# A change to a kernel

A Trainium2 kernel in raw Bass. Each change is traced through the code before it is run; then its result is given, and at the end why.

## The inputs

From the reference program:

~~~python
D_MODEL = 1024
BATCH = 1
SEQ = 512
DEPTH = 1
DEC_BATCH = 1
DEC_SEQ = 64
PAST_LEN = 512
CHUNK = 64
N_META = 16
QBLOCK = 128
EPS = 1e-6
D_SSM = 2 * D_MODEL
SSM_HEAD_DIM = 64
SSM_HEADS = D_SSM // SSM_HEAD_DIM
SSM_GROUPS = 8
SSM_HPG = SSM_HEADS // SSM_GROUPS
D_STATE = 128
CONV_W = 4
D_CONV = D_SSM + 2 * SSM_GROUPS * D_STATE
ATTN_HEADS = 16
ATTN_HEAD_DIM = 64
D_ATTN = ATTN_HEADS * ATTN_HEAD_DIM
D_FF = 2816
OFF_XBC = D_SSM
OFF_DT = OFF_XBC + D_CONV
OFF_Q = OFF_DT + SSM_HEADS
OFF_K = OFF_Q + D_ATTN
OFF_V = OFF_K + D_ATTN
OFF_F = OFF_V + D_ATTN
OFF_GS = OFF_F + ATTN_HEADS
OFF_GA = OFF_GS + D_MODEL
D_IN_PROJ = OFF_GA + D_MODEL
kernel_name = 'fox_ssd_gated_hybrid_stream'
~~~

The reference program's inputs, by name, type and shape:

~~~text
x_prompt: float32 [1, 512, 1024]
x_sample: float32 [1, 64, 1024]
cache_k: float32 [1, 1, 512, 16, 64]
cache_v: float32 [1, 1, 512, 16, 64]
cache_logf: float32 [1, 1, 512, 16]
state_ssm: float32 [1, 1, 32, 64, 128]
state_conv: float32 [1, 1, 3, 4096]
meta_tokens: float32 [16, 1024]
norm_ffn1: float32 [1, 1024]
ffn1_w_in: float32 [1, 1024, 5632]
ffn1_w_out: float32 [1, 2816, 1024]
norm_mix: float32 [1, 1024]
w_in: float32 [1, 1024, 11312]
conv_w: float32 [1, 4, 4096]
conv_b: float32 [1, 4096]
dt_bias: float32 [1, 32]
a_log: float32 [1, 32]
d_skip: float32 [1, 32]
f_bias: float32 [1, 16]
ssm_norm: float32 [1, 2048]
w_br_ssm: float32 [1, 2048, 1024]
w_br_attn: float32 [1, 1024, 1024]
w_out: float32 [1, 1024, 1024]
norm_ffn2: float32 [1, 1024]
ffn2_w_in: float32 [1, 1024, 5632]
ffn2_w_out: float32 [1, 2816, 1024]
norm_final: float32 [1024]
~~~

## The kernel

This version passes the check below. Parts that the changes do not touch are left out, as marked.

~~~python
from contextlib import ExitStack, contextmanager
import concourse.bass as bass
from concourse import mybir
F32 = mybir.dt.float32
F32R = mybir.dt.float32r
BF16 = mybir.dt.bfloat16
ALU = mybir.AluOpType
ACT = mybir.ActivationFunctionType
AX = mybir.AxisListType
P = 128
D = 1024
SAMPLE = 64
META = 16
SEQ = 512
PROMPT = META + SEQ
TOK = SAMPLE + PROMPT
PAST = 512
KT = D // P
# ... lines 19 to 21 left out
SSM_HEADS = 32
# ... lines 23 to 28 left out
OFF_Q = OFF_DT + SSM_HEADS
OFF_K = OFF_Q + D
OFF_V = OFF_K + D
OFF_F = OFF_V + D
OFF_GS = OFF_F + HEADS
OFF_GA = OFF_GS + D
# ... lines 35 to 38 left out
TILES = 5
# ... lines 40 to 42 left out
PC_CONVW, PC_CONVB, PC_NORM, PC_SSMN, PC_STATE, PC_END = 0, 128, 160, 192, 208, 304
# ... lines 44 to 51 left out
DENSE = TOK - META
DENSE_ROWS = [128, 128, 128, 128, DENSE - 512]
# ... lines 54 to 59 left out
    def up(self, k=1):
        self.n += k
        return self()
# ... lines 63 to 82 left out
PRIMED = 2
# ... lines 84 to 88 left out
OUTS = {"z": TILES, "v": TILES, "x": 2, "bc": 2, "q0": 1, "q1": 1, "k": 2, "gate": 2}
# ... lines 90 to 93 left out
JOBS = 4 * TILES
# ... lines 95 to 102 left out
QUARTERS = {1: [(0, 0), (0, 2), (0, 3), (0, 5)], 2: [(0, 2), (0, 5), (1, 0), (1, 2)], TILES: [(0, 2), (1, 2), (2, 2), (3, 2)]}
# ... lines 104 to 129 left out
def ssd_window(duos, g):
    before = {6: [("rows", 1, 0)] * (g == 0)}
    within = {
        0: some(conv_steps(g, 2, 0, (None, None, None, 1, 3, 6)) + conv_steps(g, 3, 0, (7, 10, 14, 18, 22, None))) + ((20, ("prep", g)),),
        1: some(conv_steps(g, 3, 0, (None,) * 5 + (6,))) + ((12, ("cst", g)), ),
        2: ((6, ("s1", g, 0)), (16, ("s1b", g, 0))),
        3: ((0, ("s1", g, 1)), (3, ("s2", g, 0)), (16, ("s1b", g, 1))),
        4: ((0, ("s1", g, 2)), (2, ("s2q", g, 0)), (3, ("s2", g, 1)), (16, ("s1b", g, 2)), (23, ("s2q", g, 1))),
# ... lines 138 to 144 stand in the diff
        within[6] += conv_steps(1, 0, 0, (9, 11, 13, 16, 18, 20))
        within[7] += conv_steps(1, 1, 0, (6, 10, 12, 14, 16, 20))
        within[8] += some(conv_steps(1, 2, 0, (6, 10, 16, None, None, None)))
    order = []
    for at, piece in enumerate(pieces(duos)):
# ... lines 150 to 163 left out
    at = [step[1:3] for step in order].index((0, 2))
# ... lines 165 to 167 left out
    for at, piece in enumerate(pieces(range(DUOS, DUOS + GATE_DUOS))):
# ... lines 169 to 203 left out
def lin_bank(n, t, first=False):
    if first and n == 0:
# ... lines 206 to 214 left out
    before = PAST if t == 0 else t * P - SAMPLE
    return before, before + ROWS[t]
def key_blocks(t):
    return TILES if t == 0 else t + 1
def fox_ssd_hybrid_kernel(nc, x_prompt, x_sample, cache_k, cache_v, cache_logf, state_ssm, state_conv,
                          meta_tokens, norm_ffn1, ffn1_w_in, ffn1_w_out, norm_mix, w_in, conv_w, conv_b,
                          dt_bias, a_log, d_skip, f_bias, ssm_norm, w_br_ssm, w_br_attn, w_out, norm_ffn2,
# ... lines 222 to 225 left out
    with ctx:
        def sb(name, shape, dt=F32, scope=ctx):
            return scope.enter_context(nc.sbuf_tensor(name, shape, dt))
        def sem(name):
            return ctx.enter_context(nc.semaphore(name))
# ... lines 231 to 233 left out
        acs_rows = nc.dram_tensor("acs_rows", [SSM_HEADS, TOK], F32).ap()
# ... lines 235 to 242 left out
        ones = sb("ones", [P, P])
# ... lines 244 to 248 left out
        dsk = sb("dsk", [P, SSM_HEADS])
        tokt = sb("tokt", [P, TILES, P])
        scanm = sb("scanm", [48, TOK])
        epsb = sb("epsb", [P, 1])
        rcol = sb("rcol", [P, 16])
        ps = ctx.enter_context(nc.psum_tensor("ps", [P, 8 * BANK], F32))
        passed, met = sem("passed"), sem("met")
        def bank(b, n, rows=P, at=0):
            return ps[0:rows, b * BANK + at:b * BANK + at + n]
# ... lines 258 to 265 left out
        FFN_BUFFERS = {"h": ([P, KT], F32), "xbh": ([P, KT], F32R), "xbl": ([P, KT], F32R),
                       "act": ([P], F32), "full": ([P, 2], F32), "rs": ([P], F32), "ss": ([P], F32)}
        def ffn_buffers(scope, tag, names, tok):
            return {n: sb(n + tag, FFN_BUFFERS[n][0] + [tok], FFN_BUFFERS[n][1], scope) for n in names}
        with ExitStack() as s:
            F1 = ffn_buffers(s, "1", ("h", "xbh", "xbl", "act", "rs", "full", "ss"), TOK)
            xin = sb("xin", [P, TILES, D], F32, s)
            prow = sb("prow", [P, 3, P], F32, s)
        with ExitStack() as s:
# ... lines 275 to 287 left out
            lft = sb("lft", [P, TILES, 64], F32, s)
        with ExitStack() as s:
# ... lines 290 to 293 left out
            vt = sb("vt", [P, TILES, 256], F32, s)
# ... lines 295 to 297 left out
            dec = sb("dec", [P, 4, TILES], F32, s)
# ... lines 299 to 301 left out
            zs = sb("zs", [P, 2, TILES, 256], F32, s)
# ... lines 303 to 306 left out
            with ExitStack() as g:
# ... lines 308 to 316 left out
                yg = sb("yg", [P, TILES, 256], F32, g)
# ... lines 318 to 324 left out
            with ExitStack() as g:
                bias = sb("bias", [P, 2, PAST + P + PROMPT], F32, g)
                p0 = sb("p0", [P, PAST + P], F32, g)
                pp = sb("pp", [P, 2, TOK], F32, g)
                pt = sb("pt", [P, 2, TILES * P], F32, g)
                kcr = pt[:, :, :].rearrange("p a b -> p (a b)")[:, 0:PAST * 2].rearrange("p (a c) -> p a c", a=4)
                otok = sb("otok", [P, TILES, 256], F32, g)
                ktok = sb("ktok", [P, TILES, 256], F32, g)
# ... lines 333 to 339 left out
            xul = sb("xul", [P, KT, TOK], F32R, s)
        with ExitStack() as s:
            G2 = ffn_buffers(s, "2", ("xbh", "full", "act", "rs", "ss"), DENSE)
            sb("gates_behind_heads", [P, 1178], F32, s)
            gates = sb("gates", [P, 2 * KT, DENSE], F32, s)
# ... lines 345 to 351 stand in the diff
        cleared = sem("cleared")
        lin_out, act_free, dve_free = sem("lin_out"), sem("act_free"), sem("dve_free")
        gated, full_ready, xhi_ready, x_ready = sem("gated"), sem("full_ready"), sem("xhi_ready"), sem("x_ready")
        sq_ready, sq_used, ss_ready, ss_summed = sem("sq_ready"), sem("sq_used"), sem("ss_ready"), sem("ss_summed")
        root_ready, rs_ready, a_ready, sc_ready = sem("root_ready"), sem("rs_ready"), sem("a_ready"), sem("sc_ready")
        hi_part = sem("hi_part")
        rsb_T, rsb_ready = sem("rsb_T"), sem("rsb_ready")
        h_out, h_back = sem("h_out"), [sem("h_back%d" % n) for n in range(KT // 2)]
        dch, ach, gch = sem("dch"), sem("ach"), sem("gch")
        t_pool, t_dve, t_act, t_pe, t_in, t_out = (sem("t_" + n) for n in ("pool", "dve", "act", "pe", "in", "out"))
        heads_left, ssd_left = sem("heads_left"), sem("ssd_left")
        z_used, hist_ready = sem("z_used"), sem("hist_ready")
        tap0_ready, taps_done, tanh_ready, cv_done = sem("tap0_ready"), sem("taps_done"), sem("tanh_ready"), sem("cv_done")
        brow_in, sraw_in, sraw_T, sini_ready = sem("brow_in"), sem("sraw_in"), sem("sraw_T"), sem("sini_ready")
        dec_ready, cst_T, cst_ready, cst_out = sem("dec_ready"), sem("cst_T"), sem("cst_ready"), sem("cst_out")
        xb_T, xb_ready, cb_ready, cbm_ready = sem("xb_T"), sem("xb_ready"), sem("cb_ready"), sem("cbm_ready")
        seg_ready, e_ready, m_ready, xd_ready = sem("seg_ready"), sem("e_ready"), sem("m_ready"), sem("xd_ready")
        st_ready, s_ready, yo_ready, yd_ready = sem("st_ready"), sem("s_ready"), sem("yo_ready"), sem("yd_ready")
        y_used, yg_ready, sq_done, rv_ready = sem("y_used"), sem("yg_ready"), sem("sq_done"), sem("rv_ready")
        rt_ready, yn_ready, yT_T, yT_ready, yT_out = (sem(n) for n in ("rt_ready", "yn_ready", "yT_T", "yT_ready", "yT_out"))
        st_sample = sem("st_sample")
        sf_T, sto_ready, sto_out = sem("sf_T"), sem("sto_ready"), sem("sto_out")
        kc_in, vc_in, kc_T, kc_ready = sem("kc_in"), sem("vc_in"), sem("kc_T"), sem("kc_ready")
        ktok_T, ktok_ready, k_out, v_out = sem("ktok_T"), sem("ktok_ready"), sem("k_out"), sem("v_out")
        bias_in = [sem("bias_in0"), sem("bias_in1")]
        qk_ready, s_free, p_ready, p_T = (sem(n) for n in ("qk_ready", "s_free", "p_ready", "p_T"))
        pt_ready, pv_ready, o_ready, pz_ready = sem("pt_ready"), sem("pv_ready"), sem("o_ready"), sem("pz_ready")
        o_T, oT_ready, oT_out = sem("o_T"), sem("oT_ready"), sem("oT_out")
        stage_in = [sem("stage_in0"), sem("stage_in1")]
        fin_T, fin_ready, y_out = sem("fin_T"), sem("fin_ready"), sem("y_out")
        def rows_of(w):
            return w[0].rearrange("(k p) n -> p k n", p=P)
        win1, wout1, winp = rows_of(ffn1_w_in), rows_of(ffn1_w_out), rows_of(w_in)
# ... lines 385 to 396 left out
        def _(sp):
            st = Stream()
            def load(slot, parts):
                sp.wait_ge(split_done, st.duo(PRIMED - 1))
                for dst, src in parts:
                    sp.dma_start(dst, src).then_inc(raw_ready[slot], 16)
                st.duo.up()
                st.uses[slot].up()
            def r(slot, k0, k1, c0, c1):
                return raw[:, slot, k0:k1, c0:c1]
            def wide(s, w, c):
                load(s, [(r(s, 0, 4, 0, 256), w[:, 0:4, bass.ds(c, 256)]),
                         (r(s, 4, KT, 0, 256), w[:, 4:KT, bass.ds(c, 256)])])
# ... lines 410 to 426 stand in the diff
                if n >= DUOS:
                    i, n = i + 1, n - DUOS
                kind, s, g = MID[n], MID_SLOT[n], n // 3
                if kind == "z":
                    wide(s, winp, i * 512 + g * 256)
# ... lines 432 to 447 left out
            def load_bias(i, hh):
                b, hd = hh % 2, i * 4 + hh
                for q in range(2):
                    sp.dma_start(bias[64 * q:64 * q + 64, b, 0:PAST + P],
                                 bias0_rows[bass.ds(hd, 1), q, :].to_broadcast([64, PAST + P])).then_inc(bias_in[b], 16)
                sp.dma_start(bias[:, b, PAST + P:], biasp_rows[bass.ds(hd, 1), :].to_broadcast([P, PROMPT]))\
                    .then_inc(bias_in[b], 16)
            def store_rows(to_sample, to_prompt, c, src, s):
                to_s = to_sample[0, 0].rearrange("t h d -> t (h d)")[:, bass.ds(c, 256)]
                to_p = to_prompt[0, 0].rearrange("t h d -> t (h d)")[:, bass.ds(c, 256)]
                sp.dma_start(to_s, src[0:64, 0, :]).then_inc(s, 16)
                sp.dma_start(to_p[0:64], src[64:128, 0, :]).then_inc(s, 16)
                sp.dma_start(to_p[64:448].rearrange("(t p) c -> p t c", p=P), src[:, 1:4, :]).then_inc(s, 16)
                sp.dma_start(to_p[448:528], src[0:80, 4, :]).then_inc(s, 16)
            def mid(now, steps):
                for step in flat(steps):
# ... lines 464 to 492 left out
                    elif kind == "cst":
                        sp.wait_ge(cst_ready, i * 2 + (PRIMED + g + 1))
                        for k, dst in enumerate((conv_sample[0, 0], conv_prompt[0, 0])):
                            for c0, n, off in ((0, 256, i * 512 + 256 * g), (256, P, i * 256 + (D_SSM + P * g)),
                                               (384, P, i * 256 + (D_SSM + D + P * g))):
                                sp.dma_start(dst[:, bass.ds(off, n)], cst[:, k, c0:c0 + n]).then_inc(cst_out, 16)
                    elif kind == "s4":
# ... lines 500 to 503 left out
                        for k, dst in enumerate((ssm_sample, ssm_prompt)):
                            sp.dma_start(state_rows(dst, i * 2 + g), sto[:, 2 * k:2 * k + 2, :]).then_inc(sto_out, 16)
# ... lines 506 to 533 left out
            for i in range(3):
                mid(i, LOOP_STEPS)
            mid(3, LAST_STEPS)
            load_late(GATE_DUOS + 3)
            for w in (wbs[:, 0:KT], wbs[:, KT:2 * KT], wo):
                with looped(sp, 2, st.all(), [2, 1, 1, 0, 0, 0]) as i:
# ... lines 540 to 553 stand in the diff
            def link(ins):
                ins.then_inc(gch, 1)
                pool.wait_ge(gch, chain.up())
# ... lines 557 to 570 stand in the diff
            link(pool.memset(negmask[:, :, :], 0.0))
            link(pool.affine_select(out=negmask[:, :, :], in_=negmask[:, :, :], compare_op=ALU.is_ge,
                                    fill=-NEG, base=0, pattern=[[0, 2], [-1, P]], channel_multiplier=1))
            link(pool.memset(negmask[0:64, 0, 64:80], 0.0))
            link(pool.memset(mask01[:, :, :], 1.0))
# ... lines 576 to 582 left out
            pool.wait_ge(dve_free, PRIMED + 3 * KT)
            pool.dma_start(h_spill, F1["h"][:, :, :].rearrange("p k t -> p (k t)")).then_inc(h_out, 16)
            for dst, src in ((clf[:, :, :], cache_logf[0, 0].rearrange("(a p) h -> p a h", p=P)),
# ... lines 586 to 588 left out
                pool.dma_start(dst, src).then_inc(t_in, 16)
# ... lines 590 to 595 left out
            def split_quarter(slot, c, cols, other):
# ... lines 597 to 606 left out
                k = slice(2 * c, 2 * c + 2)
# ... lines 608 to 611 left out
            def mid(now, steps):
                for step in flat(steps):
# ... lines 614 to 635 left out
                    elif kind == "s1":
# ... lines 637 to 642 left out
                        for dst, src in ((xd, tokt[0:m, t, bass.ds(hs + 32, 4)]), (xdd, tokt[0:m, t, bass.ds(hs + 64, 4)]),
                                         (xsk, dsk[0:m, bass.ds(hs, 4)])):
                            last = pool.tensor_tensor(dst[0:m, b, :].rearrange("p (h c) -> p h c", h=4), xv,
                                                      src.unsqueeze(2).to_broadcast([m, 4, HD]), ALU.mult)
# ... lines 647 to 651 left out
                    elif kind == "stage":
                        pool.wait_ge(heads_left, 4 + g)
                        settle()
                        k0, k1 = ((0, 3), (3, KT))[g]
                        to = 0
                        for c0, c1 in KEPT:
# ... lines 658 to 663 stand in the diff
            link(pool.memset(qz[:, :, :], 0.0))
            for i in range(3):
                mid(i, LOOP_STEPS)
            mid(3, LAST_STEPS)
            n = X_MIX + KT
            for src, t0 in ((os_spill, 0), (os_spill, KT)):
                with looped(pool, 4, [], []) as i:
                    for b in range(2):
# ... lines 672 to 674 left out
                        for c0, c1 in KEPT:
                            pool.dma_start(G2["full"][:, b, to:to + c1 - c0],
                                           src[bass.ds(i * 2 + (t0 + b), 1), :, c0:c1].rearrange("o p t -> p (o t)"))\
# ... lines 678 to 687 left out
        def _(act):
            st = Stream()
            chain, full, roots, scaled = Count(), Count(), Count(), Count()
# ... lines 691 to 700 left out
            def split_quarter(slot, c, free_at, cols):
# ... lines 702 to 704 left out
                k = slice(2 * c, 2 * c + 2)
# ... lines 706 to 710 left out
            def square(m):
                if m >= 3:
                    act.wait_ge(sq_used, roots.n * (KT - 1) + m - 2)
                dst = G["ss"][:, :] if m == 0 else G["full"][:, m % 2, :]
                act.activation(dst, G["h"][:, m, :], ACT.Square).then_inc(sq_ready, 1)
            def root(b):
                act.wait_ge(ss_summed, roots.up())
                act.activation(in_quarters(G["rs"][:, :]), spare(b, half), ACT.Sqrt, scale=1.0 / D, bias=epsb[:, 0:1])\
                    .then_inc(root_ready, 1)
            def upper_g(dst, m, which, src):
                act.activation(dst[:, m, 0:2 * half], src, ACT.Copy, scale=par[:, PC_NORM + KT * which + m:PC_NORM + KT * which + m + 1])\
                    .then_inc(xhi_ready, 1)
            def ffn(slots, hh, b, last=False):
                def gate_duo(i, n):
                    st.out.up(2)
                    act.wait_ge(a_ready, full(PRIMED + 1))
                    act.activation(G["act"][:, :], G["act"][:, :], ACT.Silu).then_inc(gated, 1)
                    act.wait_ge(full_ready, full(PRIMED + 1))
                    act.activation(hh[:, bass.ds(i * 2 + n, 1), 0:2 * half], G["full"][:, n:n + 1, :], ACT.Copy).then_inc(xhi_ready, 1)
                    full.up()
                for t0, nt in THIRDS:
                    if t0 == 0:
                        split(1 - slots[0], st.out())
# ... lines 734 to 739 left out
                        split(slots[0], st.out(2))
# ... lines 741 to 745 left out
                    with looped(act, nt // 2 - (t0 == 0), st.all() + [full], [2, 1, 1, 4, 0, 0, 2]) as i:
                        for n, s in enumerate(slots):
                            if t0 == 0:
                                split(slots[1 - n] if n else slots[1], st.out())
# ... lines 750 to 752 left out
                            gate_duo(i + (t0 == 0), n)
                    if t0 + nt < FF // P:
                        with looped(act, 2, st.all(), [2, 1, 1, 4, 0, 0]) as i:
                            for s in slots:
# ... lines 757 to 759 left out
                    else:
                        for n, s in enumerate(slots * 2):
# ... lines 762 to 764 left out
                            for u in range(2):
                                st.out.up()
                                m = 2 * n + u
                                act.wait_ge(dve_free, PRIMED + st.dve(2 * KT + m + 1))
                                if not last:
                                    upper_g(xuh, m, NORM_MIX, G["h"][:, m, :])
                                square(m)
                        st.dve.up(3 * KT)
            G = F1
            for dst, src in (
                    (prow[:, 0, :], conv_w[0].rearrange("j (t c) -> (j t) c", c=P)),
                    (prow[0:32, 1, :], conv_b[0].rearrange("(t c) -> t c", c=P)),
                    (prow[32:40, 1, :], norm_ffn1[0].rearrange("(t c) -> t c", c=P)),
                    (prow[40:48, 1, :], norm_mix[0].rearrange("(t c) -> t c", c=P)),
# ... lines 779 to 787 stand in the diff
            act.activation(wh[:, 0], raw[:, 0], ACT.Copy).then_inc(hi_ready, 1)
            act.wait_ge(par_T, 1)
            act.activation(par[:, :], bank(3, PC_END), ACT.Copy).then_inc(par_ready, 1)
            act.wait_ge(par_ready, 1)
            act.mul(parh[:, :], par[:, 0:PC_NORM], 0.5).then_inc(par_ready, 1)
            for f in range(KT):
                act.wait_ge(lin_out, f + 1)
                upper_g(xah, f, NORM_FFN1, bank(4 + 2 * (f % 2), TOK))
                act.activation(G["h"][:, f, :], bank(4 + 2 * (f % 2), TOK), ACT.Copy).then_inc(act_free, 1)
            act.wait_ge(act_free, KT)
            ffn((0, 1), F1["xbh"], 0)
            split(1, st.out())
            st.duo.up()
            act.wait_ge(ss_summed, roots.up())
            act.activation(rcol[:, 0:4], bank(7, 4, at=504), ACT.Sqrt, scale=1.0 / D, bias=epsb[:, 0:1])
            act.activation(rcol[0:80, 4:5], bank(7, 1, 80, at=508), ACT.Sqrt, scale=1.0 / D, bias=epsb[0:80, 0:1]).then_inc(root_ready, 1)
# ... lines 804 to 808 left out
            def stage(i, n):
                k = n - 1
                if 0 <= k < JOBS:
# ... lines 812 to 816 left out
                    act.activation(pt[:, k % 2, :].rearrange("p (b q) -> p b q", b=TILES)[:, 0:nb, 0:m],
                                   bank(6, TILES * P).rearrange("p (b q) -> p b q", b=TILES)[:, 0:nb, 0:m],
                                   ACT.Copy).then_inc(pt_ready, 1)
                if n < JOBS:
# ... lines 821 to 825 left out
                    act.activation(scores(t), scores(t), ACT.Exp, scale=-1.0, bias=mx[0:m, n % 4:n % 4 + 1],
                                   accum_out=rsum[0:m, n % 4:n % 4 + 1]).then_inc(p_ready, 1)
            def mid(now, steps):
                for step in flat(steps):
# ... lines 830 to 834 left out
                    elif kind == "lin":
# ... lines 836 to 839 left out
                        if k == "z":
                            zb = (g + t) % 2
                            act.wait_ge(z_used, i * 10 + (PRIMED + 5 * g + t - 1))
                            if steps is FIRST_STEPS:
                                act.wait_ge(rs_ready, roots())
                                act.activation(zt[0:m, zb, :], bank(b, 256, m), ACT.Tanh, scale=rcol[0:m, 8 + t:9 + t])
                                act.activation(zr[0:m, zb, :], bank(b, 256, m), ACT.Copy, scale=rcol[0:m, t:t + 1]).then_inc(act_free, 1)
                            else:
                                act.activation(zt[0:m, zb, :], bank(b, 256, m), ACT.Tanh, scale=0.5)
# ... lines 849 to 859 left out
                        elif k in ("q0", "q1"):
                            p = int(k == "q1")
                            act.activation(in_halves(qz[0:HD, 2 * p, :]), halves(b)[0:HD], ACT.Copy, scale=-SCALE)
                            act.activation(in_halves(qz[HD:P, 2 * p + 1, :]), halves(b)[HD:P], ACT.Copy, scale=-SCALE).then_inc(act_free, 1)
                        elif k == "gate":
                            out = gates[:, 2 * (n - DUOS) + t, :]
                            act.activation(out[:, 0:SAMPLE], bank(b, SAMPLE), ACT.Tanh, scale=0.5)
                            act.activation(out[:, SAMPLE:HALF - META], bank(b, HALF - SAMPLE - META, at=SAMPLE + META), ACT.Tanh, scale=0.5)
                            act.activation(out[:, HALF - META:], bank(b + 1, HALF), ACT.Tanh, scale=0.5).then_inc(act_free, 1)
# ... lines 869 to 879 left out
                    elif kind == "t1a":
# ... lines 881 to 883 left out
                        act.activation(tb[:, :], tb[:, :], ACT.Ln, bias=ones[0:48, 0:1]).then_inc(t_act, 1)
# ... lines 885 to 888 left out
                    elif kind == "t4":
                        act.wait_ge(t_pe, 2)
                        tk = bank(6, TILES * P).rearrange("p (t c) -> p t c", t=TILES)
                        act.activation(tokt[:, 0:4, :], tk[:, 0:4, :], ACT.Copy)
                        act.activation(tokt[0:80, 4, :], tk[0:80, 4, :], ACT.Copy)
                        lt = bank(4, TILES * 64).rearrange("p (t c) -> p t c", t=TILES)
# ... lines 895 to 905 left out
                    elif kind == "tap0":
# ... lines 907 to 911 left out
                        act.activation(cvt[:, j % 2, :], xp[:, j, 0:CO], ACT.Identity, scale=parh[:, bass.ds(col, 1)],
                                       bias=parh[:, bass.ds(col + PC_CONVB, 1)]).then_inc(tap0_ready, 1)
# ... lines 914 to 939 left out
                    elif kind == "s3a":
                        act.wait_ge(rv_ready, i * 2 + (g + 1))
                        act.activation(ssq[:, 0:4], ssq[:, 0:4], ACT.Sqrt)
                        act.activation(ssq[0:80, 4:5], ssq[0:80, 4:5], ACT.Sqrt).then_inc(rt_ready, 1)
                    elif kind == "s3":
                        for j, b in enumerate((6, 4)):
# ... lines 946 to 948 left out
                            act.activation(yT[:, j, :], bank(b, TOK), ACT.Copy,
                                           scale=par[:, bass.ds(i * 4 + (PC_SSMN + 2 * g + j), 1)]).then_inc(yT_ready, 1)
                    elif kind == "s4":
# ... lines 952 to 955 left out
                    elif kind == "enter":
                        act.wait_ge(ssd_left, i + 1)
                        for n in range(3):
                            act.wait_ge(ktok_T, i * 3 + (n + 1))
                            m, t1 = ROWS[2 * n], min(2 * n + 2, TILES)
# ... lines 961 to 979 left out
            G, half = G2, DENSE // 2
            stage = [Count(1), Count(1)]
            def x_upper(dst, k, b):
# ... lines 983 to 985 left out
                act.activation(dst[:, bass.ds(k, 1), 0:2 * half], G["full"][:, b:b + 1, :], ACT.Copy).then_inc(xhi_ready, 1)
            for part, dst in enumerate((xah, G["xbh"], xah)):
                act.wait_ge(lin_out, st.out())
                loads = part < 2
                with looped(act, 2, st.all() + stage, [2, 1, 1, 4, 0, 4] + [2 * loads, 2 * loads]) as i:
                    for n, s in enumerate((1, 0)):
                        split(1 - s, st.out())
                        st.duo.up()
                        for u in range(2):
# ... lines 995 to 997 left out
                            if loads:
                                x_upper(dst, m, u)
                            else:
                                act.wait_ge(dve_free, PRIMED + st.dve())
                                act.activation(dst[:, bass.ds(m, 1), 0:2 * half], G["h"][:, bass.ds(m, 1), :], ACT.Copy).then_inc(xhi_ready, 1)
            for n, s in enumerate((1, 0, 1, 0)):
                split(1 - s, st.out())
                st.duo.up()
                for u in range(2):
                    st.out.up()
                    st.dve.up()
                    m = 2 * n + u
                    act.wait_ge(dve_free, PRIMED + st.dve())
# ... lines 1011 to 1020 stand in the diff
                act.activation(G["full"][:, f % 2, :], G["h"][:, f, :], ACT.Copy,
                               scale=par[:, PC_NORM + KT * NORM_FINAL + f:PC_NORM + KT * NORM_FINAL + f + 1]).then_inc(sc_ready, 1)
        @block.vector
        def _(dve):
            st = Stream()
            chain, full, xhi, nsplit = Count(), Count(), Count(), Count()
            half = HALF
            for s in (split_done, dve_free, a_ready, full_ready, taps_done, cv_done, seg_ready, cbm_ready, m_ready, s_ready, y_used, yg_ready, s_free):
# ... lines 1029 to 1036 left out
            def x_lower(dst, k, src, hi):
                dve.wait_ge(xhi_ready, xhi.up())
                dve.tensor_tensor(dst[:, bass.ds(k, 1), 0:2 * half], src, hi[:, bass.ds(k, 1), 0:2 * half].bitcast(F32), ALU.subtract)\
                    .then_inc(x_ready, 1)
            def lower_g(dst, hi, m, which):
                dve.wait_ge(xhi_ready, xhi.up())
                dve.scalar_tensor_tensor(out=dst[:, m, 0:2 * half], in0=G["h"][:, m, :],
                                         scalar=par[:, PC_NORM + KT * which + m:PC_NORM + KT * which + m + 1],
                                         in1=hi[:, m, 0:2 * half].bitcast(F32), op0=ALU.mult, op1=ALU.subtract).then_inc(x_ready, 1)
            def gather(m):
# ... lines 1047 to 1049 left out
                if m > 1:
                    dve.wait_ge(sq_used, roots.n * (KT - 1) + m - 1)
                ins = dve.tensor_tensor(G["ss"][:, :], G["ss"][:, :], G["full"][:, m % 2, :], ALU.add)
                ins.then_inc(sq_used, 1)
                if m == KT - 1:
                    dve.wait_ge(sq_used, roots.n * (KT - 1) + m)
                    dve.sem_inc(ss_ready, 1)
            def inverse():
                dve.wait_ge(root_ready, roots.up())
                dve.reciprocal(G["rs"][:, :], G["rs"][:, :]).then_inc(rs_ready, 1)
                dve.wait_ge(rs_ready, roots())
            def add_to_h(m, b, again):
                dve.wait_ge(lin_out, st.out.up())
                if again:
                    dve.wait_ge(dve_free, st.dve(PRIMED + 1 - KT))
                hm = in_halves(G["h"][:, bass.ds(m, 1), :].rearrange("p o t -> p (o t)"))
                dve.scalar_tensor_tensor(out=hm, in0=halves(b, half=half), scalar=0.5, in1=hm, op0=ALU.mult, op1=ALU.add)\
                    .then_inc(dve_free, 1)
                st.dve.up()
            def ffn(slots, hh, hl, last=False):
                def gate_duo(i, n):
                    rs = in_halves(G["rs"][:, :])
                    dve.wait_ge(lin_out, st.out.up())
                    dve.tensor_tensor(in_halves(G["act"][:, :]), halves(4 * n, half=half), rs, ALU.mult).then_inc(a_ready, 1)
                    dve.wait_ge(lin_out, st.out.up())
                    link(dve.tensor_tensor(in_halves(G["full"][:, n, :]), halves(4 * n + 2, half=half), rs, ALU.mult))
                    dve.wait_ge(gated, hid.up())
                    dve.tensor_tensor(G["full"][:, n, :], G["full"][:, n, :], G["act"][:, :], ALU.mult).then_inc(full_ready, 1)
                    full.up()
                    dve.wait_ge(full_ready, full(PRIMED))
                    x_lower(hl, i * 2 + n, G["full"][:, n:n + 1, :], hh)
# ... lines 1081 to 1084 left out
                for t0, nt in THIRDS:
                    if t0 == 0:
                        next_split(1 - slots[0])
# ... lines 1088 to 1090 left out
                        next_split(slots[0])
# ... lines 1092 to 1094 left out
                    with looped(dve, nt // 2 - (t0 == 0), st.all() + [full, xhi, nsplit, hid, chain], [2, 1, 1, 4, 0, 0, 2, 2, 2, 2, 2]) as i:
                        for n, s in enumerate(slots):
                            next_split((slots[1 - n] if n else slots[1]) if t0 == 0 else 1 - s)
                            gate_duo(i + (t0 == 0), n)
                    if t0 + nt < FF // P:
                        with looped(dve, 2, st.all() + [nsplit], [2, 1, 1, 4, 0, 4, 2]) as i:
                            for n, s in enumerate(slots):
                                next_split(1 - s)
                                for u in range(2):
                                    add_to_h(i * 4 + (2 * n + u), 2 * (2 * n + u), t0 > 0)
                        continue
                    for n, s in enumerate(slots * 2):
# ... lines 1107 to 1115 left out
                    if not last:
                        dve.wait_ge(dve_free, st.dve(PRIMED))
                        lower_g(xul, xuh, KT - 1, NORM_MIX)
                    gather(KT - 1)
            roots, hid, squares, hparts = Count(), Count(), Count(), Count()
            dve.wait_ge(consts, 2)
            G = F1
# ... lines 1123 to 1127 left out
            ffn((0, 1), F1["xbh"], F1["xbl"])
# ... lines 1129 to 1131 left out
            dve.wait_ge(root_ready, roots.up())
            dve.reciprocal(rcol[:, 0:4], rcol[:, 0:4])
            link(dve.reciprocal(rcol[0:80, 4:5], rcol[0:80, 4:5]))
            dve.tensor_scalar(rcol[:, 8:12], rcol[:, 0:4], 0.5, None, ALU.mult)
            dve.tensor_scalar(rcol[0:80, 12:13], rcol[0:80, 4:5], 0.5, None, ALU.mult).then_inc(rs_ready, 1)
# ... lines 1137 to 1160 left out
            def mid(now, steps):
                for step in flat(steps):
# ... lines 1163 to 1257 left out
                    elif kind == "s1b":
# ... lines 1259 to 1265 left out
                        dve.tensor_tensor(mb[0:m, tau % 2, :, 0:m], eb[0:m, :, 0:m],
                                          cbm[0:m, 0:m].unsqueeze(1).to_broadcast([m, 4, m]), ALU.mult).then_inc(m_ready, 1)
# ... lines 1268 to 1326 left out
            G = G2
            dve.wait_ge(split_done, PRIMED + SPLITS_MIX + 4 * DUOS + GATE_DUOS)
            dve.wait_ge(act_free, KT + 1 + 4 * MID_OUTS + GATE_OUTS)
            for part, (hi, lo) in enumerate(((xah, xal), (G["xbh"], G["xbl"]), (xah, xal))):
                with looped(dve, 2, [nsplit, xhi, st.out, st.dve, chain], [2, 4, 4, 4, 4 * (part in (1, 2))]) as i:
                    for n, s in enumerate((1, 0)):
                        split(1 - s)
                        for u in range(2):
                            m, b = i * 4 + (2 * n + u), 2 * (2 * n + u)
                            if part < 2:
                                x_lower(lo, m, G["full"][:, u:u + 1, :], hi)
                            dve.wait_ge(lin_out, st.out.up())
                            hm = in_halves(G["h"][:, bass.ds(m, 1), :].rearrange("p o t -> p (o t)"))
                            gt = in_halves(gates[:, bass.ds(m + 8 * (part > 0), 1), :].rearrange("p o t -> p (o t)"))
                            to = hm if part == 0 else in_halves(G["act"][:, :])
                            if part:
                                dve.wait_ge(dve_free, st.dve(PRIMED))
# ... lines 1344 to 1347 left out
                            ins.then_inc(dve_free, 1)
                            st.dve.up()
                            if part == 2:
                                dve.wait_ge(dve_free, st.dve(PRIMED))
                                x_lower(lo, m, G["h"][:, bass.ds(m, 1), :], hi)
            for n, s in enumerate((1, 0, 1, 0)):
                split(1 - s)
                for u in range(2):
# ... lines 1356 to 1359 left out
                    if m:
                        lower_g(G["xbl"], G["xbh"], m - 1, NORM_FFN2)
                        gather(m - 1)
            dve.wait_ge(dve_free, st.dve(PRIMED))
            lower_g(G["xbl"], G["xbh"], KT - 1, NORM_FFN2)
            gather(KT - 1)
            ffn((1, 0), xah, xal, last=True)
            dve.wait_ge(root_ready, roots.up())
            dve.reciprocal(rcol[:, 0:4], rcol[:, 0:4])
            dve.reciprocal(rcol[0:64, 4:5], rcol[0:64, 4:5]).then_inc(rs_ready, 1)
            dve.wait_ge(rs_ready, roots())
            for f in range(KT):
                dve.wait_ge(fin_T, PRIMED + f + 1)
                pv = bank(2 * (f % 4), TILES * P).rearrange("p (t c) -> p t c", t=TILES)
                dve.tensor_tensor(ytok[:, 0:4, f * P:(f + 1) * P], pv[:, 0:4, :],
                                  rcol[:, 0:4].unsqueeze(2).to_broadcast([P, 4, P]), ALU.mult)
                dve.tensor_scalar(ytok[0:64, 4, f * P:(f + 1) * P], pv[0:64, 4, :], rcol[0:64, 4:5], None, ALU.mult).then_inc(fin_ready, 1)
        @block.tensor
        def _(pe):
            st = Stream()
            xr, full, hid, roots = Count(), Count(), Count(), Count()
# ... lines 1381 to 1410 left out
            def sum_squares(b):
                pe.wait_ge(ss_ready, roots.up())
                for a in range(4):
                    ins = pe.matmul(bank(b + a, half // 2, at=half), ones[:, :], G["ss"][:, a * half // 2:(a + 1) * half // 2],
                                    start=True, stop=True)
                ins.then_inc(ss_summed, 1)
            def ffn(slots, xh, xl, hh, hl, sums, opening=lambda at: None):
                def gate_duo(s, n, tiles_after=None, a_between=lambda at: None, b_between=lambda at: None):
                    duo_split()
                    pe.wait_ge(dve_free, st.dve(PRIMED - 2 * (n == 0)))
                    pe.wait_ge(a_ready, hid(PRIMED - 1))
                    hid.up()
                    unit(s, 0, xh, xl, KT, 4 * n, tiles_after=tiles_after, between=a_between)
                    pe.wait_ge(full_ready, full(PRIMED - 1))
                    unit(s, 1, xh, xl, KT, 4 * n + 2, between=b_between)
                    full.up()
                for t0, nt in THIRDS:
                    if t0 == 0:
                        n_at, u_at, at, b = sums
                        hooks = {(n, u): lambda now: None for n in range(2) for u in range(2)}
                        hooks[0, 0] = opening
                        hooks[n_at, u_at] = lambda now: sum_squares(b) if now == at else None
                        for n, s in enumerate(slots):
                            gate_duo(s, n, xr() - KT if n == 0 else None, hooks[n, 0], hooks[n, 1])
                            if n == n_at:
                                pe.wait_ge(root_ready, roots())
                    with looped(pe, nt // 2 - (t0 == 0), st.all() + [full, hid], [2, 0, 0, 4, 0, 0, 2, 2]) as i:
                        for n, s in enumerate(slots):
                            gate_duo(s, n)
                    xr.up(nt)
                    with looped(pe, 2, st.all(), [2, 0, 0, 4, 0, 4]) as i:
                        for n, s in enumerate(slots):
                            duo_split()
                            for u in range(2):
                                pe.wait_ge(x_ready, xr() - 1)
                                pe.wait_ge(dve_free, st.dve(PRIMED - 1))
                                unit(s, u, hh, hl, nt, 2 * (2 * n + u),
                                     before_last=lambda: pe.wait_ge(x_ready, xr()))
                                st.dve.up()
            def turn(out, in_):
                k = in_.shape[0]
# ... lines 1452 to 1463 stand in the diff
                    ins = turn(bank(4 + 2 * (f % 2), ROWS[t], at=t * P), xin[0:ROWS[t], t, f * P:(f + 1) * P])
                ins.then_inc(lin_out, 1)
            def opening(at):
                if at % 3 == 2 and at // 3 + 2 < KT:
                    feature_tile(at // 3 + 2)
# ... lines 1469 to 1474 left out
            ffn((0, 1), xah, xal, F1["xbh"], F1["xbl"], (1, 0, 11, 0), opening)
            xr.up(KT)
            duo_split()
            pe.wait_ge(dve_free, st.dve(PRIMED - 3))
            def token_sums(at):
                if at == 17:
                    pe.wait_ge(ss_ready, roots.up())
                    for t in range(TILES):
                        m = ROWS[t]
                        ins = pe.matmul(bank(7, 1, m, at=504 + t), F1["ss"][:, t * P:t * P + m], ones[:, 0:1], start=True, stop=True)
                    ins.then_inc(ss_summed, 1)
# ... lines 1486 to 1488 left out
            def give(i, k):
# ... lines 1490 to 1494 left out
                for b in range(nb):
                    c = slice(HD * hh, HD * hh + HD)
# ... lines 1497 to 1517 left out
            def turn_probs(i, k):
# ... lines 1519 to 1526 left out
                for b in range(key_blocks(t)):
                    kw = P if b < 4 or t == 0 else ROWS[4]
                    src = p0[:, b * P:b * P + P] if t == 0 else pp[0:m, t % 2, b * P:b * P + kw]
                    ins = turn(bank(6, m, kw, at=b * P), src)
# ... lines 1531 to 1541 left out
            def mid(i, steps):
                for step in steps:
# ... lines 1544 to 1568 left out
                    elif kind == "rsrow":
                        pe.wait_ge(rs_ready, roots())
                        for t in range(TILES):
                            m = ROWS[t]
                            ins = pe.matmul(bank(4, m, at=t * P), rcol[0:m, t:t + 1].to_broadcast([m, P]), ident[0:m, 0:m],
# ... lines 1574 to 1581 left out
                    elif kind == "t4":
                        pe.wait_ge(t_dve, 3)
                        pe.wait_ge(t_act, 3)
                        for t in range(TILES):
# ... lines 1586 to 1603 left out
                    elif kind == "s1":
                        t = step[2]
                        m, tau, c = ROWS[t], 5 * g + t, slice(t * P, t * P + ROWS[t])
# ... lines 1607 to 1615 left out
                    elif kind == "s2":
                        t = step[2]
                        m, tau, c = ROWS[t], 5 * g + t, slice(t * P, t * P + ROWS[t])
# ... lines 1619 to 1641 left out
                    elif kind == "s3":
# ... lines 1643 to 1645 left out
                        for j, b in enumerate((6, 4)):
                            for t in range(TILES):
                                ins = turn(bank(b, ROWS[t], at=t * P), yg[0:ROWS[t], t, j * P:(j + 1) * P])
                            ins.then_inc(yT_T, 1)
                    elif kind == "s4":
# ... lines 1651 to 1655 left out
                    elif kind == "enter":
# ... lines 1657 to 1659 left out
                        for n in range(3):
                            for t in range(2 * n, min(2 * n + 2, TILES)):
# ... lines 1662 to 1671 left out
                    elif kind == "leave":
                        pe.wait_ge(o_ready, i * JOBS + JOBS)
                        for p in range(2):
                            for t in range(TILES):
# ... lines 1676 to 1681 left out
            G, half = G2, DENSE // 2
# ... lines 1683 to 1685 left out
            for xh, xl in ((G["xbh"], G["xbl"]), (xah, xal), (G["xbh"], G["xbl"]), (xah, xal)):
                xr.up(KT)
                for n, s in enumerate((1, 0, 1, 0)):
                    duo_split()
                    for u in range(2):
                        pe.wait_ge(dve_free, st.dve(PRIMED - 1))
                        unit(s, u, xh, xl, KT, 2 * (2 * (n % 2) + u), tiles_after=xr() - KT if n == u == 0 else None)
# ... lines 1693 to 1704 stand in the diff
                if f >= 4:
                    pe.wait_ge(fin_ready, f - 3)
                for t in range(TILES):
                    m = DENSE_ROWS[t]
                    ins = turn(bank(2 * (f % 4), P, m, at=t * P), G["full"][:, f % 2, t * P:t * P + m])
                ins.then_inc(fin_T, 1)
_INS = ["x_prompt", "x_sample", "cache_k", "cache_v", "cache_logf", "state_ssm", "state_conv", "meta_tokens",
        "norm_ffn1", "ffn1_w_in", "ffn1_w_out", "norm_mix", "w_in", "conv_w", "conv_b", "dt_bias", "a_log", "d_skip",
        "f_bias", "ssm_norm", "w_br_ssm", "w_br_attn", "w_out", "norm_ffn2", "ffn2_w_in", "ffn2_w_out", "norm_final"]
_OUTS = [(1, SEQ, D), (1, SAMPLE, D), (1, 1, PROMPT, HEADS, HD), (1, 1, PROMPT, HEADS, HD), (1, 1, PROMPT, HEADS),
         (1, 1, SSM_HEADS, HD, NSTATE), (1, 1, 3, D_CONV), (1, 1, SAMPLE, HEADS, HD), (1, 1, SAMPLE, HEADS, HD),
         (1, 1, SAMPLE, HEADS), (1, 1, SSM_HEADS, HD, NSTATE), (1, 1, 3, D_CONV)]
# ... lines 1717 to 1732 left out
~~~

## The check

Each version is built for the chip and then run in the instruction-level simulator with its race detector on. The run must end, and the outputs must be finite and agree with the reference within bounds. A version can fail by a data race, a semaphore race, a deadlock, NaN or inf, wrong values, a read of memory that it has not written, or a refusal by the build. The simulator fills memory that was never written with NaN and refuses most reads of bytes that still belong to an earlier tile. The race detector takes semaphore waits and drains, with what follows from them, as order. Queue order serves between TensorE's matmuls and transposes, except in the row-tile case below; on another engine it does not order a compute instruction's write after an earlier compute instruction's read, whatever the distance. It also counts as data races, when nothing orders them, two engines on one PSUM bank and 32-partition quadrant, reads included; two matmuls from different row tiles of one tiling mode into one bank and quadrant; and two Pool instructions in which different Q7 cores both read or both write the same 16 partitions, the cores being counted from each operand's start partition. A wait on an engine's compute instruction covers its earlier compute instructions. Most reads of SBUF or PSUM bytes last written under another tensor's name are refused, padding included.

## Change 1, to the kernel above

~~~diff
--- before.py
+++ after.py
@@ -138,7 +138,7 @@
         5: ((0, ("s1", g, 3)), (1, ("s2", g, 2)), (7, ("s1b", g, 3)), (9, ("s1", g, 4)), (9, ("s2q", g, 2)), (10, ("s2", g, 3)),
             (16, ("s1b", g, 4)), (19, ("s2q", g, 3)), (20, ("s2", g, 4))),
         6: ((7, ("s2q", g, 4)), (18, ("s3a", g))),
-        7: ((2, ("s3b", g)), (11, ("s3", g)), (20, ("s4", g))),
+        7: ((2, ("s3b", g)), (15, ("s3", g)), (22, ("s4", g))),
         8: ((14, ("fetch",)),) * (g == 1),
     }
     if g == 0:
@@ -345,7 +345,8 @@
             G2.update(ffn_buffers(s, "2", ("h", "xbl"), DENSE))
             ytok = gates[:, 0:9, :].rearrange("p a b -> p (a b)")[:, 0:TILES * D].rearrange(
                 "p (t c) -> p t c", t=TILES)
-        x_in = sem("x_in")
+        x_in = [sem("x_in0"), sem("x_in1")]
+        dsk_in = sem("dsk_in")
         par_in, consts, par_T, par_ready = sem("par_in"), sem("consts"), sem("par_T"), sem("par_ready")
         raw_ready = [sem("raw_ready0"), sem("raw_ready1")]
         hi_ready, split_done, key_split = sem("hi_ready"), sem("split_done"), sem("key_split")
@@ -410,17 +411,19 @@
             def pair(s, w, c, apart):
                 load(s, [(r(s, 0, KT, 0, P), w[:, :, bass.ds(c, P)]),
                          (r(s, 0, KT, P, 256), w[:, :, bass.ds(c + apart, P)])])
-            def ffn(win, wout, slots):
+            def ffn(win, wout, slots, first=False):
                 for t0, nt in THIRDS:
                     with looped(sp, nt // 2, st.all(), [2, 1, 1, 0, 0, 0]) as i:
                         for n, s in enumerate(slots):
+                            if first and t0 == 0 and n == 1:
+                                sp.wait_ge(x_in[1], 16 * 5)
                             pair(s, win, i * 256 + (t0 + n) * P, FF)
                     with looped(sp, 2, st.all(), [2, 1, 1, 0, 0, 0]) as i:
                         for n, s in enumerate(slots):
                             c, m = i * 512 + n * 256, nt // 2
                             load(s, [(r(s, 0, m, 0, 256), wout[:, t0:t0 + m, bass.ds(c, 256)]),
                                      (r(s, m, nt, 0, 256), wout[:, t0 + m:t0 + nt, bass.ds(c, 256)])])
-            ffn(win1, wout1, (0, 1))
+            ffn(win1, wout1, (0, 1), first=True)
             load(0, [(r(0, 0, KT, 0, SSM_HEADS), winp[:, :, OFF_DT:OFF_DT + SSM_HEADS]),
                      (r(0, 0, KT, SSM_HEADS, 48), winp[:, :, OFF_F:OFF_F + HEADS])])
             def load_mid(i, n):
@@ -540,14 +543,14 @@
                     for n, s in enumerate((1, 0)):
                         wide(s, w, i * 512 + n * 256)
             ffn(win2, wout2, (1, 0))
-            for f in (KT // 2, KT):
-                c = slice((f - KT // 2) * P, f * P)
+            for f in range(2, KT + 1, 2):
+                c = slice((f - 2) * P, f * P)
                 sp.wait_ge(fin_ready, f)
                 sp.dma_start(y_prompt[0, 64:448, c].rearrange("(t p) c -> p t c", p=P), ytok[:, 1:4, c]).then_inc(y_out, 16)
                 sp.dma_start(y_sample[0, :, c], ytok[0:64, 0, c]).then_inc(y_out, 16)
                 sp.dma_start(y_prompt[0, 0:64, c], ytok[64:128, 0, c]).then_inc(y_out, 16)
                 sp.dma_start(y_prompt[0, 448:512, c], ytok[0:64, 4, c]).then_inc(y_out, 16)
-            sp.wait_ge(y_out, 128)
+            sp.wait_ge(y_out, 256)
         @block.gpsimd
         def _(pool):
             chain = Count()
@@ -557,14 +560,18 @@
             def settle():
                 pool.sem_inc(passed, 1)
             pool.sem_inc(z_used, PRIMED)
-            for dst, src in ((xin[0:64, 0, :], x_sample[0]), (xin[64:80, 0, :], meta_tokens),
-                             (xin[80:128, 0, :], x_prompt[0, 0:48]),
-                             (xin[:, 1:4, :], x_prompt[0, 48:432].rearrange("(t p) c -> p t c", p=P)),
-                             (xin[0:80, 4, :], x_prompt[0, 432:512])):
-                pool.dma_start(dst, src).then_inc(x_in, 16)
+            def input_half(n):
+                c = slice(n * D // 2, (n + 1) * D // 2)
+                for dst, src in ((xin[0:64, 0, c], x_sample[0, :, c]), (xin[64:80, 0, c], meta_tokens[:, c]),
+                                 (xin[80:128, 0, c], x_prompt[0, 0:48, c]),
+                                 (xin[:, 1:4, c], x_prompt[0, 48:432, c].rearrange("(t p) c -> p t c", p=P)),
+                                 (xin[0:80, 4, c], x_prompt[0, 432:512, c])):
+                    pool.dma_start(dst, src).then_inc(x_in[n], 16)
+            input_half(0)
             link(pool.memset(ident[:, :], 0.0))
             link(pool.affine_select(out=ident[:, :], in_=ident[:, :], compare_op=ALU.not_equal, fill=1.0,
                                     base=0, pattern=[[-1, P]], channel_multiplier=1))
+            input_half(1)
             pool.tensor_copy(identb[:, :], ident[:, :])
             pool.memset(epsb[:, :], EPS)
             pool.memset(ones[:, :], 1.0).then_inc(consts, 1)
@@ -658,6 +665,7 @@
                             pool.dma_start(G2["h"][:, k0:k1, to:to + c1 - c0], oa_spill[k0:k1, :, c0:c1].rearrange("j p t -> p j t"))\
                                 .then_inc(stage_in[g], 16)
                             to += c1 - c0
+            pool.wait_ge(dsk_in, 16)
             mid(0, FIRST_STEPS)
             pool.wait_ge(h_out, 16)
             pool.wait_ge(x_ready, X_MIX)
@@ -779,9 +787,9 @@
                     (prow[48:56, 1, :], norm_ffn2[0].rearrange("(t c) -> t c", c=P)),
                     (prow[56:64, 1, :], norm_final.rearrange("(t c) -> t c", c=P)),
                     (prow[64:80, 1, :], ssm_norm[0].rearrange("(t c) -> t c", c=P)),
-                    (prow[0:96, 2, :], state_conv[0, 0].rearrange("r (t c) -> (r t) c", c=P)),
-                    (dsk[:, :], d_skip[0:1, :].to_broadcast([P, SSM_HEADS]))):
+                    (prow[0:96, 2, :], state_conv[0, 0].rearrange("r (t c) -> (r t) c", c=P))):
                 act.dma_start(dst, src).then_inc(par_in, 16)
+            act.dma_start(dsk[:, :], d_skip[0:1, :].to_broadcast([P, SSM_HEADS])).then_inc(dsk_in, 16)
             act.wait_ge(consts, 1)
             act.wait_ge(raw_ready[0], 32)
             st.uses[0].up()
@@ -1011,10 +1019,11 @@
                     upper_g(G["xbh"], m, NORM_FFN2, G["h"][:, m, :])
                     square(m)
             ffn((1, 0), xah, 4, last=True)
-            act.wait_ge(ss_summed, roots.up())
-            act.activation(rcol[:, 0:4], bank(7, 4, at=504), ACT.Sqrt, scale=1.0 / D, bias=epsb[:, 0:1])
-            act.activation(rcol[0:64, 4:5], bank(7, 1, 64, at=508), ACT.Sqrt, scale=1.0 / D, bias=epsb[0:64, 0:1]).then_inc(root_ready, 1)
             for f in range(KT):
+                if f == 2:
+                    act.wait_ge(ss_summed, roots.up())
+                    act.activation(rcol[:, 0:4], bank(7, 4, at=504), ACT.Sqrt, scale=1.0 / D, bias=epsb[:, 0:1])
+                    act.activation(rcol[0:64, 4:5], bank(7, 1, 64, at=508), ACT.Sqrt, scale=1.0 / D, bias=epsb[0:64, 0:1]).then_inc(root_ready, 1)
                 act.wait_ge(dve_free, PRIMED + 7 * KT + 2 * KT + f + 1)
                 if f >= 2:
                     act.wait_ge(fin_T, PRIMED + f - 1)
@@ -1452,12 +1461,13 @@
                 return pe.transpose(out, in_, ident[0:k, 0:k])
             G = F1
             pe.wait_ge(consts, 2)
-            pe.wait_ge(par_in, 16 * 9)
+            pe.wait_ge(par_in, 16 * 8)
             turn(bank(3, P), prow[:, 0, :])
             turn(bank(3, 80, at=P), prow[0:80, 1, :])
             turn(bank(3, 96, at=208), prow[0:96, 2, :]).then_inc(par_T, 1)
-            pe.wait_ge(x_in, 16 * 5)
             def feature_tile(f):
+                if f % 4 == 0:
+                    pe.wait_ge(x_in[f // 4], 16 * 5)
                 if f >= 2:
                     pe.wait_ge(act_free, f - 1)
                 for t in range(TILES):
@@ -1693,12 +1703,14 @@
                         st.dve.up()
             xr.up(KT)
             ffn((1, 0), G["xbh"], G["xbl"], xah, xal, (0, 1, 2, 4))
-            pe.wait_ge(ss_ready, roots.up())
-            for t in range(TILES):
-                m = DENSE_ROWS[t]
-                ins = pe.matmul(bank(7, 1, m, at=504 + t), G["ss"][:, t * P:t * P + m], ones[:, 0:1], start=True, stop=True)
-            ins.then_inc(ss_summed, 1)
+            pe.wait_ge(dve_free, PRIMED + 9 * KT + 6)
             for f in range(KT):
+                if f == 2:
+                    pe.wait_ge(ss_ready, roots.up())
+                    for t in range(TILES):
+                        m = DENSE_ROWS[t]
+                        ins = pe.matmul(bank(7, 1, m, at=504 + t), G["ss"][:, t * P:t * P + m], ones[:, 0:1], start=True, stop=True)
+                    ins.then_inc(ss_summed, 1)
                 pe.wait_ge(sc_ready, KT + f + 1)
                 if f == 3:
                     pe.wait_ge(root_ready, roots())
~~~

### Trace

1. The diff, in order.
 - `ssd_window`: `s3` moves from 11 to 15 and `s4` from 20 to 22 in window 7.
 - `x_in` becomes two semaphores; `dsk_in` is new.
 - SP `ffn` gains `first`, with a wait on `x_in[1]` before slot 1 loads.
 - The output loop now runs per 128-column pair: f = 2, 4, 6, 8, `y_out` total 256.
 - Pool: `input_half(0)` and `input_half(1)` around the `ident` build.
 - Pool: a wait on `dsk_in` before `mid(0, FIRST_STEPS)`.
 - ACT: the `dsk` DMA now increments `dsk_in`.
 - ACT tail: the `ss_summed` wait and the two `rcol` square roots move into the f loop at f == 2.
 - PE: `par_in` waits for 8; `x_in[f // 4]` is awaited in `feature_tile`.
 - PE tail: the `ss_ready` wait and token sums move to f == 2, behind a new wait `dve_free >= PRIMED + 9*KT + 6`.

2. Window 7. Do `s3` and `s4` still keep their order? 15 < 22, and `s3b` at 2 comes first. The neighbouring convolution steps and the bodies that use banks 4 and 6 are mostly left out, so a conflict there cannot be judged from the printed lines.

3. Inputs. Each half issues five DMAs of 16 into its own semaphore, so 80 is reached only when all five have landed. The Trainium skill says only the full increment means that all the data has landed, and 80 is the full sum per half. Tiles f = 0..3 read columns 0 to 511, which is half 0; tiles 4..7 read columns 512 to 1023, and f = 4 waits on `x_in[1]`. Tiles 5..7 follow on the same PE queue. Rows are covered: 64 + 16 + 48, three full tiles, 80. The SP wait at n == 1 depends only on Pool, whose waits there are on its own `gch`, so no cycle arises. Repeating the wait in the loop is harmless because the value never falls.

4. Parameters. The remaining `par_in` sources are conv_w, conv_b, norm_ffn1, norm_mix, norm_ffn2, norm_final, ssm_norm, state_conv: eight, matching `16 * 8`. `dsk` is written by the ACT DMA under its own name; the printed reader is Pool's `s1` (`xsk`), and Pool waits for 16 before any `mid`. Closed for the printed reader.

5. Output stores. f = 2: columns 0 to 255 after `fin_ready >= 2`; f = 8: columns 768 to 1023 after 8. The `then_inc(fin_ready, 1)` sits on the second DVE write of each f, and a wait on it covers the first. Four trips of four DMAs give 256, equal to the final wait.

6. PE tail. The last third of the second `ffn` brings `dve_free` to PRIMED + 9*KT + m + 1 after `add_to_h(m)`, agreeing with the ACT line `PRIMED + 7 * KT + 2 * KT + f + 1`. Transposes for f = 0 fill banks 0 and 1, for f = 1 banks 2 and 3. The later users of these banks are m = 4 (bank 0) and m = 5 (bank 2). The new wait of 6 means m = 0..5 are finished, so both are free. At f = 2 the `ss_ready` wait follows the last gather, hence the last add, before banks 4, 5 and 7 are touched. At f = 3 `root_ready` protects bank 7 from the square-root reads. Could f == 2 deadlock? PE needs `ss_ready` from DVE; ACT needs `ss_summed`, which PE gives before it waits for `sc_ready` of f = 2. DVE needs `root_ready` before its f loop, and PE needs `fin_ready` only from f = 4. No cycle appears.

7. ACT tail. The removed position of `act.wait_ge(ss_summed, roots.up())` stood before every write of the f loop. What went with it? The loop writes `G["full"][:, f % 2, :]`. The same two slots serve the squares: `dst = ... G["full"][:, m % 2, :]`, read on DVE by `gather(m)`: `G["ss"] + G["full"][:, m % 2, :]`. So square 6 sits in slot 0 and square 7 in slot 1.

8. Which gathers does ACT know to be finished at f = 0? `square(m)` waits `sq_used >= roots.n * (KT - 1) + m - 2`. Each gather from 1 on adds one, so for m = 7 the wait is 5 past the base: gathers 1..5. Gather 6 (slot 0) and gather 7 (slot 1) are not covered.

9. Do the remaining waits cover them? f = 0 waits `dve_free >= PRIMED + 73`, f = 1 waits `PRIMED + 74`. Before `square(7)` ACT has already waited for m = 7, which is PRIMED + 80, so these waits add nothing. `fin_T` is waited only from f = 2. `gather(KT - 1)` is printed after the m loop on DVE, so after the eighth `dve_free` increment; a wait on that increment says nothing about the later gather. Could PE relay it? PE's `ss_summed` is awaited only at f == 2, after f = 0 and f = 1 have been issued.

10. By hand: ACT runs `square(7)` into slot 1, then the f = 0 copy of `h[0]` into slot 0, then the f = 1 copy of `h[1]` into slot 1. DVE, released by square 7's `sq_ready`, runs `gather(7)` reading slot 1 only after `sq_used` shows gather 6. No increment from `gather(7)` reaches ACT before the f = 1 write. Formerly the chain gather 7, `ss_ready`, PE sums, `ss_summed` ordered it. This is an unordered write after read between two engines. Slot 0 with gather 6 lacks a `sq_used` wait too, though the exact place of that gather is in left-out lines.

11. Weighing. The counts in steps 3 to 6 close. The slot 1 pair lacks ordering on every schedule, independent of timing, so the race detector should flag it. Overwritten squares would also disturb the final norm, but the race is met first. A data race on SBUF is the forecast.

Verdict before the run: it fails with a data race (chance of passing: 5 in 100).

### Result

The version failed with a data race.

~~~text
RaceCondition: Single-core race (core 0)
WRITE(full2) without proper synchronization with prior op READ(full2) which is DVE instruction #1614, but this WRITE is only synchronized with DVE instructions through #1613.
Prior Instruction I-8869 : DVE TensorTensor wait:S[sq_used]>=26 out=[dt.float32@ss2_set:[[576, 128], [1, 576]]] in=[dt.float32@ss2_set:[[576, 128], [1, 576]], dt.float32@full2_set:[[1152, 128], [1, 576]]] op=AluOpType.add  update:S[sq_used]++1
Current Instruction I-5006 : ACT Activation wait:S[dve_free]>=75 out=[dt.float32@full2_set:[[1152, 128], [1, 576]]] in=[dt.float32@h2_set:[[4608, 128], [1, 576]], 0, dt.float32@par_set+184:[[304, 128], [1, 1]], 0] func=ActivationFunctionType.Copy  update:S[sc_ready]++1
~~~

## Trying a fix

Steps 8 to 10 found it. The write waiting for `dve_free` 75 is f = 0 into slot 0; the read waiting for `sq_used` 26 (3 * 7 + 5) is gather 6. ACT needs `sq_used` 27 there, and 28 at f = 1 for gather 7 in slot 1.

~~~diff
--- before.py
+++ after.py
@@ -1021,4 +1021,6 @@
             ffn((1, 0), xah, 4, last=True)
             for f in range(KT):
+                if f < 2:
+                    act.wait_ge(sq_used, roots.n * (KT - 1) + KT - 2 + f)
                 if f == 2:
                     act.wait_ge(ss_summed, roots.up())
~~~

With `roots.n` still 3, the waits are 27 and 28, reached by gathers 6 and 7. Both gathers depend only on squares issued earlier on ACT, so no cycle arises. Gather 7 itself waits for 27, so its increment follows those that the first wait counts. From f = 2 `fin_T` guards the slots. The remaining risk is a fault hidden later in the tail, in the shared PSUM banks or the split stores, whose printed counts close. Chance of passing: 90 in 100.

The patched version passed the check.

The run confirms that waits for 27 and 28 remove the reported race and that no other fault follows in the simulator; the patched version was not run on a chip. The patch cures the fault and keeps every hunk, giving up only the f = 0 and f = 1 copies running before gathers 6 and 7. "Both gathers depend only on squares" is too narrow: `add_to_h`, ahead of them on DVE, waits for `lin_out`. No cycle results.

## Why change 1 failed

The rule comes from the message and from the Trainium skill's architecture page: engines run in parallel, and unsynchronised access to one memory is a real hazard. Before the change, `act.wait_ge(ss_summed, roots.up())` ahead of the f loop protected both slots, through `sem_inc(ss_ready, 1)` after gather 7 and the PE sums. A chip could sum overwritten squares; not run.

The trace in hindsight. The forecast was right. Steps 7 to 9 decided it and hold. Step 11 put "The slot 1 pair" first; the message names slot 0, which step 10 gave second. The slot 1 pair, f = 1 against gather 7, is a second race by the same reading, not run separately; the patched version closes it with the wait for 28. Step 10 rested on left-out lines for the `sq_ready` release and for the place of gather 6; the message settles that gather 6 comes after the synchronised point. The patched version settles, for the simulator, the doubt of step 2 about window 7.

To carry over. When a wait is moved later, list every access that its engine makes between the old place and the new one, and check that something else still orders each of them after the earlier accesses that it conflicts with. Here these were two slot writes and, among the earlier accesses, the last reader of each slot.
